# A change to a kernel

A Trainium2 kernel in Tile for eight cores. Each change is traced through the code before it is run; then its result is given, and at the end why.

## The inputs

From the reference program:

~~~python
D_MODEL = 1024
BATCH = 1
SEQ = 2048
DEPTH = 1
CHUNK = 64
Q_BLOCK = 128
HEAD_DIM = 64
D_MIX = D_MODEL
A_HEADS = 8
A_WIDTH = A_HEADS * HEAD_DIM
A_KV_DIM = HEAD_DIM
IDX_HEADS = 4
IDX_DIM = 64
TOPK_MAX = 256
B_HEADS = 8
B_KV_HEADS = 2
B_GROUP = B_HEADS // B_KV_HEADS
B_WIDTH = B_HEADS * HEAD_DIM
WINDOW = 128
WIN_CHUNKS = WINDOW // CHUNK
N_ALIBI = A_HEADS + B_HEADS
ALPHA = (2 * DEPTH) ** 0.25
BETA = (8 * DEPTH) ** -0.25
LN_EPS = 1e-5
SPLITS = (A_WIDTH, A_KV_DIM, A_KV_DIM, A_WIDTH, IDX_HEADS * IDX_DIM, IDX_DIM, IDX_HEADS,
          B_WIDTH, B_KV_HEADS * HEAD_DIM, B_KV_HEADS * HEAD_DIM, B_WIDTH)
IN_COLS = sum(SPLITS)
V_SLICES = (2, 9)
kernel_name = "hybrid_dsa_swa_sink_deepnorm"
_drawn_inputs = setup_float32
def setup_float32(seed: int = 0) -> dict:
    key = jax.random.key(0)
    k_x, k_in, k_out, k_sink, k_g, k_b = jax.random.split(key, 6)
    x = jax.random.normal(k_x, (BATCH, SEQ, D_MODEL), jnp.float32)
    col_scale = np.concatenate([np.full((s,), BETA if i in V_SLICES else 1.0, np.float32)
                                for i, s in enumerate(SPLITS)])
    w_in = (jax.random.normal(k_in, (DEPTH, D_MODEL, IN_COLS), jnp.float32)
            * (D_MODEL ** -0.5) * jnp.asarray(col_scale))
    w_out = jax.random.normal(k_out, (DEPTH, D_MIX, D_MODEL), jnp.float32) * (D_MIX ** -0.5) * BETA
    sinks = jax.random.normal(k_sink, (DEPTH, B_HEADS), jnp.float32) * 0.5
    ln_g = 1.0 + 0.02 * jax.random.normal(k_g, (DEPTH, D_MODEL), jnp.float32)
    ln_b = 0.02 * jax.random.normal(k_b, (DEPTH, D_MODEL), jnp.float32)
    return {"x": x, "w_in": w_in, "w_out": w_out, "sinks": sinks, "ln_g": ln_g, "ln_b": ln_b}
def setup_float32(seed=0):
    import zlib
    import numpy as np
    out = dict(_drawn_inputs(seed))
    spreads = {}
    factors = {}
    for name, (base, spread) in spreads.items():
        noise = np.random.default_rng([zlib.crc32(name.encode()), seed]).standard_normal(out[name].shape)
        drawn = base * np.exp(spread * noise) if base else spread * noise
        out[name] = __import__('jax').numpy.asarray(drawn.astype(out[name].dtype))
    for name, factor in factors.items():
        out[name] = (out[name] * factor).astype(out[name].dtype)
    return out
def setup_inputs():
    return {k: jnp.asarray(v).astype(jnp.bfloat16) for k, v in setup_float32(0).items()}
~~~

## The kernel

This version passes the check below. Parts that the changes do not touch are left out, as marked.

~~~python
import math
from statistics import NormalDist
import numpy as np
import ml_dtypes
import concourse.bass as bass
import concourse.tile as tile
from concourse import mybir
from concourse.kernels.custom_comms.mesh import tile_mesh_einops_device
from concourse.libnrt import PhysicalAddress, get_dma_mask_from_physical
from concourse.replica_groups import logical_to_physical_core_id
BF = mybir.dt.bfloat16
F32 = mybir.dt.float32
ACTF = mybir.ActivationFunctionType
ALU = mybir.AluOpType
AX = mybir.AxisListType
bf = ml_dtypes.bfloat16
# ... lines 17 to 22 left out
SLOPES = np.array([2.0 ** (-8.0 * (i + 1) / 16) for i in range(16)], dtype=np.float32)
SLA, SLB = SLOPES[0::2], SLOPES[1::2]
ALPHA = float(2 ** 0.25)
NEG = -1e18
HO = [0, 2, 4, 6, 1, 3, 5, 7]
# ... lines 28 to 34 left out
def host_consts():
    ident = np.eye(128, dtype=np.float32)
# ... lines 37 to 41 left out
    T, j = q // 128, q % 128
    chunk = 16 * T + 15 - j // 8
    t0 = 64 * chunk + j % 8
# ... lines 45 to 60 left out
    e2 = np.zeros((8, 128, 8, 2, 8), np.float32)
    sl = np.arange(128)
    for r in range(8):
        for cd in range(2):
            for i in range(8):
                t = 64 * (1 - cd) + 8 * r + i
                d = np.maximum(sl - t, 0)
                e2[r, :, :, cd, i] = np.exp(-2.0 * sla[None, :] * d[:, None])
    eb = np.zeros((8, 128, 2, 4, 8), np.float32)
    for r in range(8):
        for i in range(8):
            d = np.abs(64 + 8 * r + i - sl)
            for hh in range(8):
                eb[r, :, hh // 4, hh % 4, i] = np.exp(-SLB[hh] * d)
    vis = np.zeros((128, 16), np.float32)
    for p in range(128):
        vis[p] = np.where(np.arange(16) <= 15 - p // 8, 0.0, NEG)
    nd = NormalDist()
    tab = np.zeros((128, 9, 2), np.float32)
    for t in range(2):
        nk = 1024 * (t + 1)
        for p in range(128):
# ... lines 83 to 85 left out
            ah = 1.1 * math.sqrt(nk / (tg - 1.0) - 1.0)
            al = 1.1 * math.sqrt(max(nk / (n - tg) - 1.0, 0.01))
            z = nd.inv_cdf(1 - kr / n) if kr < n else -3.0
            fh = min(n * (1 - nd.cdf(ah)) - tg, -1.0)
            fl = max(n * (1 - nd.cdf(-al)) - tg, 1.0)
            tab[p, :, t] = [z, ah, -al, tg, -tg, -1e17 if n <= 256 else 1e38, fh, fl, nk / 2 - tg]
    tie = np.zeros((18, 2048), np.float32)
    tie[0] = -((s + 1) // 128 * 128)
    tie[1] = -((s + 1) % 128)
    tsel = np.zeros((18, 128), np.float32)
    tsel[0:2] = EPSZ
    for c in range(16):
        tie[2 + c] = np.where(s // 64 > 16 + c, NEG, 0.0)
        tsel[2 + c, 8 * (15 - c):8 * (15 - c) + 8] = 1.0
# ... lines 100 to 109 stand in the diff
    x, w_in, w_out = ins["x"][0], ins["w_in"][0], ins["w_out"][0]
    out = outs[0][0]
    ov = out.rearrange("(t c r i) d -> t c i r d", t=2, c=16, r=8, i=8)
    oh = out.rearrange("(t c p) d -> t c p d", t=2, c=16)
    SYNC = mybir.DependencyInfo(mybir.DependencyClass.Sync, mybir.DependencyReason.DATA)
    with (
        tc.sbuf_pool(name="pers", bufs=1) as P,
        tc.sbuf_pool(name="work", bufs=2) as W,
        tc.sbuf_pool(name="work1", bufs=1) as W1,
        tc.psum_pool(name="psa", bufs=2) as PSA,
        tc.psum_pool(name="psl", bufs=2) as PSL,
        tc.psum_pool(name="pso", bufs=1) as PSO,
        nc.allow_low_precision("bf16"),
    ):
        def psa():
            return PSA.tile([128, 512], F32, name="ps")
        def psl():
            return PSL.tile([128, 2, 512], F32, name="pl")
        def psbf():
            t = PSA.tile([128, 512], F32, name="ps")
# ... lines 130 to 139 left out
        ident = P.tile([128, 128], BF, name="ident")
        perm = P.tile([128, 128], BF, name="perm")
        nc.sync.dma_start(out=ident[:], in_=C["ident"][:, :])
        pid = nc.sync.partition_id()
        nc.sync.dma_start(out=xk, in_=x[bass.ds(pid * 256, 256), :].rearrange("(a p) d -> p a d", p=128))
        w_qi, _ = loadw("w_qi", 1152, 324)
        w_kv, _ = loadw("w_kv", 512, 128, 4096)
        nc.sync.dma_start(out=perm[:], in_=C["perm"][:, :])
        xq = P.tile([128, 2, 1024], BF, name="xq")
        xv = x.rearrange("(t c r i) d -> t r c i d", t=2, c=16, r=8, i=8)
        for t in range(2):
            nc.sync.dma_start(out=xq[:, t, :], in_=xv[t, bass.ds(pid, 1), :, :, :])
        w_kb, _ = loadw("w_kb", 1988, 256, 5120)
        e2 = P.tile([128, 8, 16], BF, name="e2")
        eb = P.tile([128, 64], BF, name="eb")
        qa = P.tile([128, 8, 256], BF, name="qa")
        R1 = P.tile([128, 8, 2, 256], BF, name="R1")
        nc.sync.dma_start(out=R1[64:72, :, 1, :], in_=C["alk"].rearrange("a (r c) -> a r c", r=8))
        nc.sync.dma_start(out=qa[64:72, :, :], in_=C["alq"][bass.ds(pid, 1), :, :].rearrange("o a (h q) -> (o a) h q", h=8))
# ... lines 159 to 161 left out
        bulk = []
        def loadbig(c0):
            u, o = WOFF[c0]
            v = big[u][:, o:o + 4096].rearrange("p (k c) -> p k c", k=8)
            bulk.append(nc.sync.dma_start(out=v, in_=wv[:, :, c0:c0 + 512]))
            return v
        w_qa = loadbig(0)
        first_bulk = bulk.pop()
        w_gb = loadbig(2244)
        w_ga = loadbig(640)
        w_qb = loadbig(1476)
        bulk.append(nc.sync.dma_start(out=e2[:], in_=C["e2"][bass.ds(pid, 1), :, :].rearrange("o p (h c) -> (o p) h c", h=8)))
# ... lines 174 to 179 stand in the diff
        lg = P.tile([128, 1024], BF, name="lg")
        lb = P.tile([128, 1024], BF, name="lb")
        bulk.append(nc.sync.dma_start(out=lg[:], in_=ins["ln_g"][0:1, :].broadcast_to([128, 1024])))
        bulk.append(nc.sync.dma_start(out=lb[:], in_=ins["ln_b"][0:1, :].broadcast_to([128, 1024])))
        vis = P.tile([128, 16], F32, name="vis")
        nc.gpsimd.dma_start(out=vis[:], in_=C["vis"][:, :])
        tab = P.tile([128, 9, 2], F32, name="tab")
        nc.gpsimd.dma_start(out=tab[:], in_=C["tab"].rearrange("p (c t) -> p c t", t=2))
        sm = P.tile([128, 11], F32, name="sm")
        nc.gpsimd.dma_start(out=sm[:], in_=C["sm"][:, :])
        tsel = P.tile([128, 128], BF, name="tsel")
        nc.vector.memset(tsel[:], 0.0)
        nc.gpsimd.dma_start(out=tsel[0:18, :], in_=C["tsel"][:, :])
        tie = P.tile([128, 2048], BF, name="tie")
        nc.vector.memset(tie[:], 0.0)
        nc.gpsimd.dma_start(out=tie[0:18, :], in_=C["tie"][:, :])
# ... lines 196 to 201 stand in the diff
        fuel = P.tile([128, 512], BF, name="fuel")
        nc.vector.memset(fuel[:], 0.0)
        def keep_warm(n, ps):
            for _ in range(n):
                nc.tensor.matmul(ps, lhsT=fuel[:, 0:128], rhs=fuel[:], start=True, stop=True)
        keep_warm(10, psa()[:])
        xkT = early[:, 2048:4096].rearrange("p (k c) -> p k c", k=8)
        xqT = P.tile([128, 8, 256], BF, name="xqT")
        def xpose(src, dst, idn):
# ... lines 211 to 219 left out
        def projT(ps, lhs, rhs):
            for k in range(8):
                nc.tensor.matmul(ps, lhsT=lhs(k), rhs=rhs[:, k, :], start=(k == 0), stop=(k == 7))
        xpose(xk, xkT, ident)
        S1 = P.tile([64, 2, 256], BF, name="S1")
        nc.gpsimd.memset(R1[64:128, :, 0, :], 0.0)
        ps = psa()
        projT(ps[0:64, 0:256], lambda k: w_qi[:, k, 256:320], xkT)
        projT(ps[0:64, 256:512], lambda k: w_kv[:, k, 0:64], xkT)
        s1 = nc.vector.tensor_copy(S1[:].rearrange("p a c -> p (a c)"), ps[0:64, :])
        S2 = P.tile([128, 648], BF, name="S2")
        R2 = P.tile([128, 8, 648], BF, name="R2")
        with tc.collective(replica_groups=GROUP, shared_outs=[R1[0:64]], sems=1) as cg:
            n1 = cg.remote_dma_broadcast_einops(R1[0:64].rearrange("p r a c -> p r (a c)"), S1[:].rearrange("p a c -> p (a c)"),
                                                remote_sem=cg.sems[0], repeat="R p f -> S p R f")
            xpose(xq, xqT, perm)
            ps = psa()
            projT(ps[:, 0:256], lambda k: w_kb[:, k, 0:128], xkT)
            nc.scalar.copy(S2[:, 0:256], ps[:, 0:256])
# ... lines 239 to 242 left out
            for t in (1, 0):
                ps = psa()
# ... lines 245 to 248 left out
                for h in range(4):
                    eng = nc.vector if t == 1 else nc.gpsimd
                    dgi = eng.tensor_scalar(dg[:, t, h, :], ident[:], wi[:, t, h:h + 1], None, ALU.mult)
                    if t == 1 and h == 0:
                        tc.add_manual_dep(first_bulk.ins, dgi.ins.name, SYNC, reason="behind the first exchange")
# ... lines 254 to 257 left out
            for m in range(2):
                ps = psa()
# ... lines 260 to 262 left out
            cg.wait_inc(cg.sems[0], n1, acquire=[R1[0:64]])
        def values_proj():
            for a in range(2):
                ps = psa()
# ... lines 267 to 277 left out
        def exchange2():
            with tc.collective(replica_groups=GROUP, shared_outs=[R2[:]], sems=1) as cg:
                n2 = cg.remote_dma_broadcast_einops(R2[:], S2[:], remote_sem=cg.sems[0], repeat="R p f -> S p R f")
                cg.wait_inc(cg.sems[0], n2, acquire=[R2[:]])
        def va_blk(b):
            o = 256 + 196 * (b % 2)
            return R2[:, b // 2, o:o + 65]
# ... lines 285 to 287 left out
        NK = [1024, 2048]
        Sc = [P.tile([128, NK[t]], F32, name="Sc%d" % t) for t in range(2)]
# ... lines 290 to 304 left out
        def score_sum(t, sc, R):
            ps = psa()
# ... lines 307 to 320 left out
        def evict_qa(po, u, v, eng):
            eng(qa[0:64, 4 * u + 2 * v:4 * u + 2 * v + 2, :], po[64 * u:64 * u + 64, v].rearrange("p (b q) -> p b q", b=2), 0.125)
        qb = P.tile([128, 32, 2, 4, 8], BF, name="qb")
        nc.gpsimd.memset(qb[0:64, :, 1], 0.0)
        nc.gpsimd.memset(qb[64:128, :, 0], 0.0)
        def wide():
            return PSO.tile([128, 2, 512], F32, name="O")
        def proj_qb():
            po = wide()
            proj_heads(po, w_qb)
            return po
        def proj_heads(po, w):
            for m in range(4):
                projT(po[:, m // 2, 256 * (m % 2):256 * (m % 2) + 256], lambda k: w[:, k, 128 * m:128 * m + 128], xqA)
        def evict_qb(po, kv, u, eng):
            eng(qb[64 * kv:64 * kv + 64, :, kv, u::2, :].rearrange("p c m i -> p m c i"),
                po[64 * u:64 * u + 64, kv, :].rearrange("p (m c i) -> p m c i", m=2, i=8), 0.125)
        gA = P.tile([128, 2, 512], BF, name="gA")
        gB = P.tile([128, 4, 256], BF, name="gB")
        silus = []
        def proj_ga():
            po = wide()
            for t in range(2):
                for k in range(8):
                    nc.tensor.matmul(po[:, t, :], lhsT=xqT[:, k, 128 * t:128 * t + 128], rhs=w_ga[:, k, :],
                                     start=(k == 0), stop=(k == 7))
            return po
        def silu(dst, po):
            silus.append(nc.scalar.activation(dst[:].rearrange("p a b -> p (a b)"), po[:].rearrange("p a b -> p (a b)"), ACTF.Silu))
        def cs(n):
            return n
        Pb = P.tile([128, 32, 64], BF, name="Pb")
        ones = P.tile([128, 64], BF, name="ones")
        nc.gpsimd.memset(ones[:], 1.0)
        vbS = P.tile([128, 16, 128], BF, name="vbS")
        def shift_vb():
            for a in range(2):
                o = 256 + 196 * a + 65
                nc.gpsimd.dma_start(out=vbS[64:128].rearrange("p (r a) d -> p a r d", a=2)[:, a],
                                    in_=R2[0:64, :, o:o + 128])
            nc.gpsimd.memset(vbS[0:64, 0, :], 0.0)
            nc.gpsimd.dma_start(out=vbS[0:64].rearrange("p (r a) d -> p a r d", a=2)[:, 1],
                                in_=R2[64:128, :, 256 + 65:256 + 65 + 128])
            nc.gpsimd.dma_start(out=vbS[0:64].rearrange("p (r a) d -> p a r d", a=2)[:, 0, 1:8],
                                in_=R2[64:128, 0:7, 452 + 65:452 + 65 + 128])
        yB = P.tile([128, 32, 4, 8], BF, name="yB")
        es = P.tile([128, 4], F32, name="es")
        def window_logits(g):
            ps = psa()
            for u in range(8):
                n = 8 * g + u
                c = cs(n)
                if c == 0:
                    nc.tensor.matmul(ps[:, 64 * u:64 * u + 64], lhsT=R2[:, 0, 0:128], rhs=qb[:, n],
                                     start=True, stop=True)
                    continue
                s0 = 64 * (c - 1)
                r0, o0 = s0 // 256, s0 % 256
                if o0 + 128 <= 256:
                    nc.tensor.matmul(ps[:, 64 * u:64 * u + 64], lhsT=R2[:, r0, o0:o0 + 128], rhs=qb[:, n],
                                     start=True, stop=True)
                else:
                    nc.tensor.matmul(ps[0:64, 64 * u:64 * u + 64], lhsT=R2[:, r0, 192:256], rhs=qb[:, n],
                                     start=True, stop=True)
                    nc.tensor.matmul(ps[64:128, 64 * u:64 * u + 64], lhsT=R2[:, r0 + 1, 0:64], rhs=qb[:, n],
                                     start=True, stop=True)
            return ps
        def window_exp(g, ps):
            pe_ = W.tile([128, 8, 64], BF, name="pe_")
            nc.scalar.activation(pe_[:].rearrange("p a b -> p (a b)"), ps[:], ACTF.Exp)
            nc.gpsimd.tensor_tensor(Pb[:, 8 * g:8 * g + 8, :], pe_[:], eb[:].unsqueeze(1).broadcast_to([128, 8, 64]),
                                    ALU.mult)
        def window_first():
            ps0 = wide()[:, 0, :]
            nc.tensor.matmul(ps0[64:128, 0:64], lhsT=R2[:, 0, 0:64], rhs=qb[:, 0], start=True, stop=True)
            return ps0
        def window_first_exp(ps0):
            nc.gpsimd.memset(Pb[0:64, 0, :], 0.0)
            pe0 = W1.tile([128, 64], BF, name="pe0")
            nc.scalar.activation(pe0[64:128, :], ps0[64:128, 0:64], ACTF.Exp)
            nc.gpsimd.tensor_tensor(Pb[64:128, 0, :], pe0[64:128, :], eb[64:128, :], ALU.mult)
        def window_sums(g, po, pl):
            for u in range(16):
                n = 16 * g + u
                c = cs(n)
                for kv in range(2):
                    if c % 2 == 1:
                        vv = vb_blk((c - 1) // 2, kv)
                    else:
                        vv = vbS[:, c // 2, 64 * kv:64 * kv + 64]
                    for w in range(2):
                        nc.tensor.matmul(po[64 * w:64 * w + 64, 32 * u + 16 * kv:32 * u + 16 * kv + 16], lhsT=vv,
                                         rhs=Pb[:, n, 32 * kv:32 * kv + 32].rearrange("p (m w i) -> p w m i", w=2, i=8)[:, w],
                                         start=True, stop=True, skip_group_check=True)
            for w in range(2):
                nc.tensor.matmul(pl[64 * w:64 * w + 64, :], lhsT=ones[:],
                                 rhs=Pb[:, 16 * g:16 * g + 16, :].rearrange("p n (m w i) -> p w n m i", w=2, i=8)[:, w],
                                 start=True, stop=True, skip_group_check=True)
# ... lines 419 to 427 stand in the diff
            nc.scalar.activation(rc[:], rc[:], ACTF.Exp, scale=-1.0)
        def window_out(g, w):
            tmp = W1.tile([128, 512], F32, name="tmp")
            nc.vector.scalar_tensor_tensor(tmp[:], w[0], 1.0 / ALPHA, w[3][:], ALU.mult, ALU.mult)
            nc.gpsimd.tensor_tensor(yB[:, 16 * g:16 * g + 16],
                                    tmp[:].rearrange("p (c j i) -> p c j i", j=4, i=8),
                                    gB[:, :, 128 * g:128 * g + 128].rearrange("p j (c i) -> p c j i", i=8), ALU.mult)
        PB = [P.tile([128, 7168], BF, name="early"), P.tile([128, 4096], BF, name="big0"),
              P.tile([128, 4096], BF, name="big1"), P.tile([128, 8192], BF, name="big2")]
# ... lines 437 to 445 left out
        def Pv(t, b):
            u, o = off[t, b]
            return PB[u][:, o:o + 8 * NQ[t][b]].rearrange("p (h q) -> p h q", h=8)
        def attn_logits(t, b, masked):
            nq = NQ[t][b]
            ps2 = psl()
            for g in range(2):
                lv = ps2[:, g, 0:4 * nq].rearrange("p (h q) -> p h q", h=4)
                nc.tensor.matmul(lv, lhsT=R1[0:72, b // 2, 1, 128 * (b % 2):128 * (b % 2) + 128],
                                 rhs=qa[0:72, 4 * g:4 * g + 4, 128 * t:128 * t + nq], start=True, stop=not masked)
                if masked:
                    nc.tensor.matmul(lv, lhsT=sel[t][:, 128 * b:128 * b + 128], rhs=hide[:, :, 0:nq], start=False, stop=True)
            return ps2
        def attn_exp(t, b, ps2):
            nq = NQ[t][b]
            nc.scalar.activation(Pv(t, b).rearrange("p (g h) q -> p g (h q)", g=2), ps2[:, :, 0:4 * nq], ACTF.Exp)
            if b >= 8 * t:
                nc.gpsimd.tensor_tensor(Pv(t, b)[:, :, nq - 16:nq], Pv(t, b)[:, :, nq - 16:nq], e2[:], ALU.mult)
        I32 = mybir.dt.int32
# ... lines 465 to 471 left out
        V = nc.vector
        TT = V.tensor_tensor
        def st(name, shape, dt=F32):
            return P.tile([128] + shape, dt, name=name)[:]
        LH = st("LH", [2, 2, 2])
        X = [st("X%d" % u, [2, 2]) for u in range(2)]
        E = st("E", [2, 2])
# ... lines 479 to 525 left out
        def search_init(lin, HP, LN):
# ... lines 527 to 538 left out
            TT(c2, LH[:, 1, 0, :], LH[:, 0, 0, :], ALU.subtract)
            V.tensor_scalar(c2, c2, 0.05, None, ALU.mult)
            TT(c1, LH[:, 0, 0, :], c2, ALU.add)
            TT(c2, LH[:, 1, 0, :], c2, ALU.subtract)
            TT(c1, c1, lin[:, 0, :], ALU.max)
            TT(X[0][:, 0, :], c1, c2, ALU.min)
        def remember(it):
            x_ = X[it % 2]
            TT(e_, x_[:, 1, :], x_[:, 1, :], ALU.mult)
            V.tensor_scalar(m3, e_, 16.0, None, ALU.is_le)
            V.copy_predicated(E, m3.unsqueeze(1).broadcast_to([128, 2, 2]), x_)
        def search_pass(it, bg):
            x_, xn = X[it % 2], X[(it + 1) % 2]
            f = x_[:, 1, :]
            count(x_)
            if it > 0:
                xp = X[(it - 1) % 2]
                TT(e_, xp[:, 1, :], xp[:, 1, :], ALU.mult)
                bg()
                V.tensor_scalar(m3, e_, 16.0, None, ALU.is_le)
                V.tensor_scalar(LH[:, :, 1, :], LH[:, :, 1, :], GAM, None, ALU.mult)
                V.copy_predicated(E, m3.unsqueeze(1).broadcast_to([128, 2, 2]), xp)
            TT(f[:, 0:1], cA, tab[:, 4, 0:1], ALU.add)
            V.scalar_tensor_tensor(f[:, 1:2], cS, -0.5, tab[:, 8, 1:2], ALU.mult, ALU.add)
            if it < NP - 1:
                V.tensor_scalar(m2[:, 0, :], f, 0.0, None, ALU.is_gt)
                V.tensor_scalar(m2[:, 1, :], f, 0.0, None, ALU.is_le)
                V.copy_predicated(LH, m2.unsqueeze(2).broadcast_to([128, 2, 2, 2]),
                                  x_.unsqueeze(1).broadcast_to([128, 2, 2, 2]))
                interpolate(xn[:, 0, :])
            else:
                remember(it)
        sel = [P.tile([128, NK[t]], BF, name="sel%d" % t) for t in range(2)]
        NM = 7
        mT = P.tile([128, NM, 128], BF, name="mT")
        Wt = [P.tile([128, NK[t]], F32, name="Wt%d" % t) for t in range(2)]
        cat = P.tile([128, 2, 9], F32, name="cat")
        nE = st("nE", [2])
        c16 = P.tile([128, 16], F32, name="c16")
# ... lines 578 to 588 stand in the diff
                V.tensor_scalar(sel[t][:, sl], Sc[t][:, sl], T, None, ALU.is_lt)
        def mask_T():
            pt = psl()[:, 0, :].bitcast(BF).rearrange("p (k c) -> p k c", k=8)
            for b in range(NM):
                nc.tensor.transpose(pt[:, b, :], sel[1][:, 128 * b:128 * b + 128], ident[:])
            V.tensor_scalar(mT[:], pt[:, 0:NM, :], -1.0, 1.0, ALU.mult, ALU.add)
        def attn_mult(b):
            TT(Pv(1, b), Pv(1, b), mT[:, b, :].unsqueeze(1).broadcast_to([128, 8, 128]), ALU.mult)
        def attn_pv(t, O, b, start, stop):
            nq = NQ[t][b]
            for p_, h in enumerate(HO):
                nc.tensor.matmul(O[h // 4][0:nq, 65 * (h % 4):65 * (h % 4) + 65], lhsT=Pv(t, b)[:, p_, :],
# ... lines 601 to 619 stand in the diff
                nc.tensor.matmul(po[n2], lhsT=ident[:], rhs=xq[:, t, sl], start=True, stop=False)
                for k in range(4):
                    nc.tensor.matmul(po[n2], lhsT=yBT[t][:, k, :], rhs=wo[:, 4 + k, sl], start=False, stop=False)
        def out_transpose(ygs, pl):
            pts, yTs = [], []
            for g in range(2):
                pt = pl[:, g, :].bitcast(BF).rearrange("p (k c) -> p k c", k=8)
                for k in range(2):
                    nc.tensor.transpose(pt[:, k, :], ygs[g][:, 128 * k:128 * k + 128], perm[:])
                pts.append(pt)
            for g in range(2):
                yT = W1.tile([128, 2, 128], BF, name="yT%d" % g)
                nc.scalar.copy(yT[:], pts[g][:, 0:2, :])
                yTs.append(yT)
            return yTs
        def out_second(po, yTs):
            for g in range(2):
                for n2 in range(2):
                    for k in range(2):
                        nc.tensor.matmul(po[n2], lhsT=yTs[g][:, k, :], rhs=wo[:, 2 * g + k, 512 * n2:512 * n2 + 512],
                                         start=False, stop=(g == 1 and k == 1))
        def layer_norm(t, po):
            sd = W.tile([128, 2, 6], F32, name="sd")
            for n2 in range(2):
                V.bn_stats(sd[:, n2, :], po[n2])
            mv = W.tile([128, 2], F32, name="mv")
            V.bn_aggr(mv[:], sd[:])
            rs = W.tile([128, 1], F32, name="rs")
            after_table(nc.scalar.activation(rs[:], mv[:, 1:2], ACTF.Ln, bias=zc[:, 3:4]))
            nc.scalar.activation(rs[:], rs[:], ACTF.Exp, scale=-0.5)
            nm = W.tile([128, 1], F32, name="nm")
            V.scalar_tensor_tensor(nm[:], mv[:, 0:1], -1.0, rs[:], ALU.mult, ALU.mult)
            yn = [W1.tile([128, 512], BF, name="yn%d" % u) for u in range(2)]
            yo = [W.tile([128, 512], BF, name="yo%d" % u) for u in range(2)]
            for n2 in range(2):
                sl = slice(512 * n2, 512 * n2 + 512)
                nc.scalar.activation(yn[n2][:], po[n2], ACTF.Identity, bias=nm[:], scale=rs[:])
                TT(yn[n2][:], yn[n2][:], lg[:, sl], ALU.mult)
                TT(yo[n2][:], yn[n2][:], lb[:, sl], ALU.add)
            return yo
        def ship(t, yo, cc):
            evs = [every[t][u][:, :, :, :] for u in range(2)]
            for arm in tc.SwitchCoreId([mybir.EngineType.Pool, mybir.EngineType.SP], n=512):
# ... lines 663 to 674 left out
                else:
                    to = PhysicalAddress.from_phys(phys[0], node_id=arm.node_id_4)
                    for u in range(2):
                        cc.remote_dma(every[t][u][:, rank - 1, :, :], yo[u][:], remote_sem=cc.sems[2 * t + u], pid=to.pnc,
                                      routing_id=to.rid, dma_engine_mask=masks[rank])
        yBT = [P.tile([128, 4, 128], BF, name="yBT%d" % t) for t in range(2)]
# ... lines 681 to 686 left out
        def load_table():
            p = nc.scalar.preload_act_table_set("natural_log_exp_and_others")
            for i in silus:
                tc.add_manual_dep(p.ins, i.ins.name, NOSYNC, reason="tables")
            table.append(p)
        def after_table(i):
            tc.add_manual_dep(i.ins, table[0].ins.name, NOSYNC, reason="tables")
        with tc.manual_schedule(engines={ENG.PE, ENG.DVE, ENG.Activation}):
            order = [(1, 0), (1, 1), (0, 0), (0, 1), (1, 2), (1, 3)]
            Rs, L, S, WL = {}, {}, {}, {}
            for n, (t, sc) in enumerate(order):
                Rs[n], f = score_dots(t, sc)
                if n == 0:
                    for d in bulk:
                        tc.add_manual_dep(d.ins, f.ins.name, SYNC, reason="bulk loads behind the first exchange")
# ... lines 702 to 715 left out
            gb_ = psl()
            proj_heads(gb_, w_gb)
            S["q"] = psl()
            proj_heads(S["q"], w_qb)
            ga_ = proj_ga()
            search_init(*sst)
            def before(it):
                if it == 1:
                    S["qa"] = psl()
                    proj_qa(S["qa"])
# ... lines 726 to 729 left out
                elif it == 5:
                    L[0] = attn_logits(1, 0, False)
                    L[1] = attn_logits(1, 1, False)
            mul, mulv = nc.scalar.mul, V.tensor_scalar_mul
            def acts(it):
                if it == 0:
                    silu(gB, gb_)
                elif it == 1:
                    evict_qb(S["q"], 1, 0, mul)
                    evict_qb(S["q"], 1, 1, mul)
                    evict_qb(S["q"], 0, 0, mul)
                elif it == 2:
                    silu(gA, ga_)
                    load_table()
                elif it == 3:
                    window_exp(0, WL[0])
                    WL[2] = window_logits(2)
                    window_first_exp(WL["f"])
                    window_exp(1, WL[1])
                    WL[3] = window_logits(3)
                    evict_qa(S["qa"], 0, 0, mul)
# ... lines 751 to 757 stand in the diff
                elif it == 5:
                    attn_exp(1, 0, L[0])
                    L[2] = attn_logits(1, 2, False)
                    window_recip(S["w"])
                elif it == 6:
                    S["w1"] = window_sums(1, psa()[:], psa()[:])
                    attn_exp(1, 1, L[1])
                    L[3] = attn_logits(1, 3, False)
                    attn_exp(1, 2, L[2])
                    L[4] = attn_logits(1, 4, False)
                elif it == 7:
                    ww = wide()
                    S["po"] = [ww[:, 0, :], ww[:, 1, :]]
                    out_first(0, S["po"])
                    attn_exp(1, 3, L[3])
            def dves(it):
                if it == 2:
                    evict_qb(S["q"], 0, 1, mulv)
                elif it == 3:
                    evict_qa(S["qa"], 1, 0, mulv)
# ... lines 778 to 789 stand in the diff
                acts(it)
            V.tensor_scalar(nE, E[:, 0, :], -PEN, None, ALU.mult)
# ... lines 792 to 797 stand in the diff
                nc.gpsimd.tensor_tensor(Wt[1][:, sl], Sc[1][:, sl], Wt[1][:, sl], ALU.subtract)
            window_recip(S["w1"])
            V.max(cat[:, 0, 1:9], Wt[0][:])
            L[5] = attn_logits(1, 5, False)
            keep_warm(4, S["w1"][1])
            attn_exp(1, 4, L[4])
            L[6] = attn_logits(1, 6, False)
            attn_exp(1, 5, L[5])
            attn_exp(1, 6, L[6])
            extract_T(0)
            V.max(c16[:, 8:16], Wt[1][:, 1024:2048])
            window_out(1, S["w1"])
            wfin(1)
            V.max(c16[:, 0:8], Wt[1][:, 0:1024])
            V.max(cat[:, 1, 1:9], c16[:])
            extract_T(1)
            O = [psa()[:], psa()[:]]
            def masked(t, b):
                attn_exp(t, b, attn_logits(t, b, True))
            masked(0, 0)
            masked(0, 1)
            for b in range(2, 8):
                masked(0, b)
                attn_pv(0, O, b - 2, b == 2, False)
            mask_T()
# ... lines 823 to 828 stand in the diff
                for b in range(NM):
                    attn_mult(b)
                yT = out_transpose(yg, psl())
                masked(1, 9)
                masked(1, 10)
                out_second(S["po"], yT)
                O = [psa()[:], psa()[:]]
                seq = [0, 7, 1, 8, 2, 9, 3, 10, 4, 11, 5, 12, 6, 13, 14, 15]
                done = 0
                for b in range(11, 16):
                    masked(1, b)
# ... lines 840 to 845 stand in the diff
                out_first(1, po)
                for c in seq[done:]:
                    attn_pv(1, O, c, False, c == 15)
                tr = wide()
# ... lines 850 to 855 stand in the diff
~~~

## The check

Each version is built for the chip and then run in the instruction-level simulator with its race detector on. The run must end, and the outputs must be finite and agree with the reference within bounds. A version can fail by a data race, a semaphore race, a deadlock, NaN or inf, wrong values, a read of memory that it has not written, or a refusal by the build. The simulator fills memory that was never written with NaN and refuses most reads of bytes that still belong to an earlier tile. Tile gives a tile its slot at its first write; tiles of one tag take their slots in the order in which the code first writes them, while other ready work may be reordered; a deadlock over slots is found when the kernel is built.

## Change 1, to the kernel above

~~~diff
--- before.py
+++ after.py
@@ -100,10 +100,18 @@
     hide = np.zeros((128, 4, 128), np.float32)
     for q_ in range(128):
         hide[q_, :, q_] = -1e9
+    tq = np.zeros((8, 128, 2), np.float32)
+    ebl = np.zeros((8, 64, 128), np.float32)
+    for r in range(8):
+        tq[r, :, 0], tq[r, :, 1] = t0[0:128] + 8 * r, t0[128:256] + 8 * r
+        for hh in range(8):
+            for i in range(8):
+                ebl[r, 8 * hh + i] = -SLB[hh] * np.abs(64 + 8 * r + i - sl)
     sm = np.tile(np.array([1, -1, 0, 1, 2, 3, 4, 5, 6, 7, 8], np.float32)[None], (128, 1))
     return dict(ident=ident.astype(bf), perm=perm.astype(bf), alq=alq.reshape(8, 8, 2048).astype(bf), alk=alk.astype(bf),
                 e2=e2.reshape(8, 128, 128).astype(bf), eb=eb.reshape(8, 128, 64).astype(bf),
-                vis=vis, tab=tab.reshape(128, 18), tie=tie.astype(bf), tsel=tsel.astype(bf), hide=hide.reshape(128, 512).astype(bf), sm=sm)
+                vis=vis, tab=tab.reshape(128, 18), tie=tie.astype(bf), tsel=tsel.astype(bf), hide=hide.reshape(128, 512).astype(bf), sm=sm,
+                tq=tq, ebl=ebl, pos=s.astype(np.float32)[None])
 def kernel(tc, ins, outs):
     nc = tc.nc
     C = {k: nc.inline_tensor(v, name="cst_" + k) for k, v in host_consts().items()}
@@ -174,6 +182,10 @@
         bulk.append(nc.sync.dma_start(out=eb[:], in_=C["eb"][bass.ds(pid, 1), :, :].rearrange("o p c -> (o p) c")))
         hide = P.tile([128, 4, 128], BF, name="hide")
         bulk.append(nc.sync.dma_start(out=hide[:], in_=C["hide"].rearrange("p (a q) -> p a q", a=4)))
+        tq = P.tile([128, 2], F32, name="tq")
+        bulk.append(nc.sync.dma_start(out=tq[:], in_=C["tq"][bass.ds(pid, 1), :, :].rearrange("o p c -> (o p) c")))
+        ebl = P.tile([64, 128], F32, name="ebl")
+        bulk.append(nc.sync.dma_start(out=ebl[:], in_=C["ebl"][bass.ds(pid, 1), :, :].rearrange("o p c -> (o p) c")))
         wo = P.tile([128, 8, 1024], BF, name="wo")
         bulk.append(nc.sync.dma_start(out=wo[:, 0:4, :], in_=w_out[0:512, :].rearrange("(k p) c -> p k c", p=128)))
         bulk.append(nc.sync.dma_start(out=wo[:, 4:8, :], in_=w_out[512:1024, :].rearrange("(k p) c -> p k c", p=128)))
@@ -196,6 +208,18 @@
         sk = P.tile([128, 4], BF, name="sk")
         for u in range(2):
             nc.gpsimd.dma_start(out=sk[64 * u:64 * u + 64, :], in_=ins["sinks"][0:1, u::2].broadcast_to([64, 4]))
+        Z = P.tile([128, 2, 5], F32, name="Z")
+        skc = P.tile([128, 4], F32, name="skc")
+        skn = P.tile([128, 4], F32, name="skn")
+        onef = P.tile([128, 1], F32, name="onef")
+        nc.gpsimd.memset(onef[:], 1.0)
+        nc.gpsimd.tensor_scalar(skc[:], sk[:], -60.0, 40.0, ALU.max, ALU.min)
+        nc.gpsimd.tensor_tensor(skn[:], sk[:], skc[:], ALU.subtract)
+        nc.gpsimd.tensor_scalar(skn[:], skn[:], 0.0, None, ALU.not_equal)
+        for j in range(3):
+            nc.gpsimd.tensor_tensor(skn[:, 0:1], skn[:, 0:1], skn[:, j + 1:j + 2], ALU.add)
+        for t in range(2):
+            nc.gpsimd.tensor_copy(Z[:, t, 4:5], skn[:, 0:1])
         warm = P.tile([128, 1], F32, name="warm")
         nc.gpsimd.memset(warm[:], 0.0)
         nc.scalar.activation(warm[:], warm[:], ACTF.Silu)
@@ -419,9 +443,12 @@
             ls = W1.tile([128, 16, 4, 8], F32, name="ls")
             rc = W1.tile([128, 512], F32, name="rc")
             return po, pl, ls, rc
-        def window_ls(w):
-            nc.vector.tensor_tensor(w[2][:], w[1].rearrange("p (c j i) -> p c j i", j=4, i=8),
-                                    es[:].unsqueeze(1).unsqueeze(3).broadcast_to([128, 16, 4, 8]), ALU.add)
+        wsum = [P.tile([128, 1], F32, name="wsum%d" % t) for t in range(2)]
+        def window_ls(w, t):
+            nc.vector.scalar_tensor_tensor(w[2][:], w[1].rearrange("p (c j i) -> p c j i", j=4, i=8), 0.0,
+                                           es[:].unsqueeze(1).unsqueeze(3).broadcast_to([128, 16, 4, 8]), ALU.add, ALU.add,
+                                           accum_out=wsum[t][:])
+            nc.gpsimd.tensor_scalar(Z[:, t, 3:4], wsum[t][:], 1e19, None, ALU.is_gt)
         def window_recip(w):
             rc = w[3]
             after_table(nc.scalar.activation(rc[:], w[2][:].rearrange("p c j i -> p (c j i)"), ACTF.Ln))
@@ -578,11 +605,18 @@
         def pen(h):
             sl = slice(1024 * h, 1024 * h + 1024)
             nc.scalar.activation(Wt[1][:, sl], Sc[1][:, sl], ACTF.Relu, bias=nE[:, 1:2], scale=PEN)
+        jj, sb = st("jj", [2]), st("sb", [2])
+        def search_check():
+            nc.gpsimd.tensor_scalar(jj, E[:, 1, :], -1.0, 4.25, ALU.mult, ALU.add)
+            nc.gpsimd.tensor_scalar(jj, jj, 12582912.0, -12582912.0, ALU.add, ALU.add)
+            nc.gpsimd.tensor_tensor(sb, E[:, 1, :], E[:, 1, :], ALU.mult)
+            nc.gpsimd.tensor_scalar(sb, sb, 16.0, None, ALU.is_gt)
+            nc.gpsimd.tensor_tensor(sb, sb, tab[:, 5, :], ALU.mult)
+            nc.gpsimd.tensor_scalar(Z[:, :, 2], sb, 0.0, 1.0, ALU.max, ALU.min)
         def extract_T(t):
             V.tensor_copy(cat[:, t, 0:1], E[:, 0, t:t + 1])
-            jj, T, o9 = st("jj%d" % t, [1]), st("T%d" % t, [1]), st("o9%d" % t, [9])
-            V.tensor_scalar(jj, E[:, 1, t:t + 1], -1.0, 4.0, ALU.mult, ALU.add)
-            V.scalar_tensor_tensor(o9, sm[:, 2:11], jj, cat[:, t, :], ALU.is_equal, ALU.mult, accum_out=T)
+            T, o9 = st("T%d" % t, [1]), st("o9%d" % t, [9])
+            V.scalar_tensor_tensor(o9, sm[:, 2:11], jj[:, t:t + 1], cat[:, t, :], ALU.is_equal, ALU.mult, accum_out=T)
             TT(T, T, tab[:, 5, t:t + 1], ALU.min)
             for u in range(t + 1):
                 sl = slice(1024 * u, 1024 * u + 1024)
@@ -601,19 +635,113 @@
                                  rhs=va_blk(b), start=(start and h % 4 == 0), stop=stop,
                                  skip_group_check=True)
         every = [[nc.dram_tensor("every%d%d" % (t, u), [16, 7, 8, 512], BF) for u in range(2)] for t in range(2)]
+        lc = [P.tile([128, 8], F32, name="lc%d" % t) for t in range(2)]
+        flag = [P.tile([1, 1], I32, name="flag%d" % t) for t in range(2)]
+        junk4 = P.tile([128, 4], F32, name="junk4")
         def normalise(t, O):
             ygs = []
+            rl = W.tile([128, 8], F32, name="rl")
+            Ovs = [O[g][:, 0:260].rearrange("p (h e) -> p h e", e=65) for g in range(2)]
             for g in range(2):
-                rl = W.tile([128, 4], F32, name="rl%d" % g)
+                V.tensor_scalar(lc[t][:, 4 * g:4 * g + 4], Ovs[g][:, :, 64], 1e-30, 1e30, ALU.max, ALU.min)
+            V.reciprocal(rl[:], lc[t][:])
+            for g in range(2):
                 ya = W1.tile([128, 4, 64], F32, name="ya%d" % g)
                 yg = W.tile([128, 256], BF, name="yg%d" % g)
-                Ov = O[g][:, 0:260].rearrange("p (h e) -> p h e", e=65)
-                V.reciprocal(rl[:], Ov[:, :, 64])
-                TT(ya[:], Ov[:, :, 0:64], rl[:].unsqueeze(2).broadcast_to([128, 4, 64]), ALU.mult)
+                TT(ya[:], Ovs[g][:, :, 0:64], rl[:, 4 * g:4 * g + 4].unsqueeze(2).broadcast_to([128, 4, 64]), ALU.mult)
                 V.scalar_tensor_tensor(yg[:], ya[:].rearrange("p h e -> p (h e)"), 1.0 / ALPHA,
                                        gA[:, t, 256 * g:256 * g + 256], ALU.mult, ALU.mult)
                 ygs.append(yg)
+            for g in range(2):
+                V.scalar_tensor_tensor(junk4[:], Ovs[g][:, :, 64], 0.0, lc[t][:, 4 * g:4 * g + 4], ALU.add, ALU.not_equal,
+                                       accum_out=Z[:, t, g:g + 1])
             return ygs
+        def raise_flag(t, O):
+            ps = O[0][0:1, 300:305]
+            nc.tensor.matmul(ps, lhsT=onef[:], rhs=Z[:, t, :], start=True, stop=True, skip_group_check=True)
+            V.reduce_max(flag[t][:], ps, axis=AX.X)
+            return nc.values_load(flag[t][0:1, 0:1])
+        def recompute(t, po, Op, S_):
+            nk, nb, fl = NK[t], NK[t] // 128, "p a b -> p (a b)"
+            V.tensor_copy(Wt[t][:], Sc[t][:])
+            for _ in range(32):
+                V.max(c16[:, 0:8], Wt[t][:])
+                V.match_replace(out=Wt[t][:], in_to_replace=c16[:, 0:8], in_values=Wt[t][:], imm_value=-3e38)
+            V.tensor_scalar(sel[t][:], Wt[t][:], -1e38, None, ALU.is_gt)
+            V.scalar_tensor_tensor(sel[t][:], Sc[t][:], -1e17, sel[t][:], ALU.is_lt, ALU.max)
+            skb, skf = W1.tile([64, 1], BF, name="skb"), W1.tile([64, 1], F32, name="skf")
+            for hh in range(8):
+                nc.sync.dma_start(out=skb[8 * hh:8 * hh + 8, :], in_=ins["sinks"][0:1, hh:hh + 1].broadcast_to([8, 1]))
+            V.tensor_copy(skf[:], skb[:])
+            Lw = Wt[1][0:64, 0:512].rearrange("p (c s) -> p c s", c=4)
+            Pw = PB[0][0:64, 0:512].rearrange("p (c s) -> p c s", c=4)
+            mw, lw, ew = (W1.tile([64, 4], F32, name=n) for n in ("mw", "lw", "ew"))
+            tr_ = S_[:, 1, :].bitcast(BF).rearrange("p (k c) -> p k c", c=64)
+            def b4(v):
+                return v[:].unsqueeze(2).broadcast_to([64, 4, 128])
+            for n0 in range(16 * t, 16 * t + 16, 4):
+                for u in range(4):
+                    n = n0 + u
+                    k0 = 64 * (n - 1)
+                    for hf in range(2):
+                        kk = max(k0 + 64 * hf, 0)
+                        nc.tensor.matmul(S_[0:64, 0, 128 * u + 64 * hf:128 * u + 64 * hf + 64],
+                                         lhsT=qb[:, n].rearrange("p a b c -> p (a b c)"),
+                                         rhs=R2[:, kk // 256, kk % 256:kk % 256 + 64], start=True, stop=True,
+                                         skip_group_check=True)
+                TT(Lw, S_[0:64, 0, :].rearrange("p (c s) -> p c s", c=4), ebl[:].unsqueeze(1).broadcast_to([64, 4, 128]), ALU.add)
+                if n0 == 0:
+                    V.memset(Lw[:, 0, 0:64], -1e30)
+                V.reduce_max(mw[:], Lw, axis=AX.X)
+                V.tensor_scalar(mw[:], mw[:], skf[:], None, ALU.max)
+                TT(Lw, Lw, b4(mw), ALU.subtract)
+                nc.scalar.activation(Lw, Lw, ACTF.Exp)
+                nc.scalar.activation(ew[:], mw[:], ACTF.Exp, bias=skf[:], scale=-1.0)
+                V.reduce_sum(lw[:], Lw, axis=AX.X)
+                TT(lw[:], lw[:], ew[:], ALU.add)
+                V.reciprocal(lw[:], lw[:])
+                TT(Pw, Lw, b4(lw), ALU.mult)
+                for u in range(4):
+                    nc.tensor.transpose(tr_[:, u, :], Pw[:, u, :], ident[0:64, 0:64])
+                V.tensor_copy(Pb[:, n0:n0 + 4, :], tr_[:, 0:4, :])
+            window_sums(t, S_[:, 0, :], S_[:, 1, :])
+            V.scalar_tensor_tensor(yB[:, 16 * t:16 * t + 16], S_[:, 0, :].rearrange("p (c j i) -> p c j i", j=4, i=8), 1.0 / ALPHA,
+                                   gB[:, :, 128 * t:128 * t + 128].rearrange("p j (c i) -> p c j i", i=8), ALU.mult, ALU.mult)
+            V.tensor_copy(yBT[t][:].rearrange("p j (c i) -> p j c i", i=8),
+                          yB[:, 16 * t:16 * t + 16].rearrange("p c j i -> p j c i"))
+            out_first(t, po)
+            D = Wt[0][:] if t == 0 else Sc[1][:]
+            L = Wt[1][:, 0:nk]
+            nc.sync.dma_start(out=D, in_=C["pos"][0:1, 0:nk].broadcast_to([128, nk]))
+            V.tensor_scalar(D, D, tq[:, t:t + 1], 0.0, ALU.subtract, ALU.abs_max)
+            Pn = PB[0][:, 0:nk]
+            PT = PB[0][:, 2048:2048 + nk].rearrange("p (b q) -> p b q", q=128)
+            ygs = [W.tile([128, 256], BF, name="yg%d" % g) for g in range(2)]
+            mx, l1 = W1.tile([128, 1], F32, name="mx"), W1.tile([128, 1], F32, name="l1")
+            for h in range(8):
+                for u in range(t + 1):
+                    sl = slice(1024 * u, 1024 * u + 1024)
+                    for v in range(2):
+                        nc.tensor.matmul(S_[:, v, :], lhsT=qa[0:64, HO.index(h), 128 * t:128 * t + 128],
+                                         rhs=R1[0:64, 4 * u + 2 * v:4 * u + 2 * v + 2, 1, :], start=True, stop=True)
+                    V.scalar_tensor_tensor(L[:, sl], D[:, sl], -float(SLA[h]), S_[:].rearrange(fl), ALU.mult, ALU.add)
+                V.scalar_tensor_tensor(L, sel[t][:], -1e30, L, ALU.mult, ALU.add)
+                V.reduce_max(mx[:], L, axis=AX.X)
+                V.tensor_scalar(mx[:], mx[:], -1.0, None, ALU.mult)
+                nc.scalar.activation(Pn, L, ACTF.Exp, bias=mx[:], accum_out=l1[:])
+                trs = S_[:].rearrange(fl).bitcast(BF).rearrange("p (k c) -> p k c", c=128)
+                for b in range(nb):
+                    nc.tensor.transpose(trs[:, b, :], Pn[:, 128 * b:128 * b + 128], ident[:])
+                V.tensor_copy(PT, trs[:, 0:nb, :])
+                oh_ = Op[:, 64 * h:64 * h + 64]
+                for b in range(nb):
+                    nc.tensor.matmul(oh_, lhsT=PT[:, b, :], rhs=va_blk(b)[:, 0:64], start=(b == 0), stop=(b == nb - 1),
+                                     skip_group_check=True)
+                V.reciprocal(l1[:], l1[:])
+                V.tensor_scalar(l1[:], l1[:], 1.0 / ALPHA, None, ALU.mult)
+                V.scalar_tensor_tensor(ygs[h // 4][:, 64 * (h % 4):64 * (h % 4) + 64], oh_, l1[:],
+                                       gA[:, t, 64 * h:64 * h + 64], ALU.mult, ALU.mult)
+            out_second(po, out_transpose(ygs, S_))
         def out_first(t, po):
             for n2 in range(2):
                 sl = slice(512 * n2, 512 * n2 + 512)
@@ -751,7 +879,7 @@
                 elif it == 4:
                     ww = wide()
                     S["w"] = window_sums(0, ww[:, 0, :], ww[:, 1, :])
-                    after_table(nc.scalar.activation(es[:], sk[:], ACTF.Exp))
+                    after_table(nc.scalar.activation(es[:], skc[:], ACTF.Exp))
                     window_exp(2, WL[2])
                     window_exp(3, WL[3])
                     evict_qa(S["qa"], 0, 1, mul)
@@ -778,12 +906,12 @@
                 elif it == 4:
                     evict_qa(S["qa"], 1, 1, mulv)
                 elif it == 5:
-                    window_ls(S["w"])
+                    window_ls(S["w"], 0)
                 elif it == 6:
                     window_out(0, S["w"])
                     wfin(0)
                 elif it == 7:
-                    window_ls(S["w1"])
+                    window_ls(S["w1"], 1)
             for it in range(NP):
                 before(it)
                 search_pass(it, lambda: dves(it))
@@ -792,6 +920,7 @@
             V.tensor_scalar(Wt[0][:], Sc[0][:], E[:, 0, 0:1], -1e30, ALU.is_ge, ALU.mult)
             pen(1)
             pen(0)
+            search_check()
             TT(Wt[0][:], Sc[0][:], Wt[0][:], ALU.add)
             for h in (1, 0):
                 sl = slice(1024 * h, 1024 * h + 1024)
@@ -823,6 +952,7 @@
             attn_pv(0, O, 6, False, False)
             attn_pv(0, O, 7, False, True)
             yg = normalise(0, O)
+            bad0 = raise_flag(0, O)
             with tc.collective(replica_groups=GROUP, shared_outs=[e[:, :, :, :] for ee in every for e in ee], sems=4) as cc:
                 masked(1, 7)
                 masked(1, 8)
@@ -840,6 +970,8 @@
                     for c in seq[done:done + 2]:
                         attn_pv(1, O, c, c == 0, False)
                     done += 2
+                with tc.If(bad0 > 0):
+                    recompute(0, S["po"], psl()[:, 0, :], psl())
                 yo = layer_norm(0, S["po"])
                 ship(0, yo, cc)
                 po = [psl()[:, 0, :], psl()[:, 0, :]]
@@ -850,6 +982,9 @@
                 yg = normalise(1, O)
                 keep_warm(2, tr[:, 0, :])
                 yT = out_transpose(yg, wide())
+                bad1 = raise_flag(1, O)
                 out_second(po, yT)
+                with tc.If(bad1 > 0):
+                    recompute(1, po, psa()[:], wide())
                 yo = layer_norm(1, po)
                 ship(1, yo, cc)
~~~

### Trace

1. Hunks in order.
- Host: adds `tq` [8,128,2], `ebl` [8,64,128], `pos` [1,2048], all fp32.
- Loads: SBUF tiles `tq` and `ebl`, appended to `bulk`.
- Sinks: `Z` [128,2,5], `skc`, `skn`, `onef`, on GpSimd.
- `window_ls(w, t)`: `tensor_tensor` becomes `scalar_tensor_tensor` with `accum_out`; a GpSimd compare fills `Z[:, t, 3:4]`.
- `search_check`: `jj`, `sb`, `Z[:, :, 2]`; `extract_T` uses the shared `jj`.
- `normalise`: clamped `lc`, one reciprocal, `Z[:, t, 0:2]`.
- `raise_flag`: fp32 matmul into columns 300:305 of `O[0]`, int32 reduction, register load.
- `recompute`: fallback under `tc.If`, using psl, psa and wide tiles.
- Calls: `skc` for `es`, the new `window_ls` arguments, `search_check()`, two flags, two Ifs.

2. Host names. `t0[0:128] + 8 * r` uses the 256-entry token table. `s` is the 2048-long position vector used by `tie[0]`, so `pos` is [1,2048]. `sl` is `np.arange(128)`, and `ebl[r, 8*hh+i]` takes 128 values. The DMA shapes agree: `C["tq"][pid]` gives [128,2] and `C["ebl"][pid]` gives [64,128].

3. Is every byte of `Z` written before the flag matmul reads `rhs=Z[:, t, :]`? Column 4 comes from `nc.gpsimd.tensor_copy(Z[:, t, 4:5], skn[:, 0:1])` for both t. Column 3 comes from `window_ls` at it 5 (t=0) and it 7 (t=1). Column 2 comes from `search_check` for both t. Columns 0 and 1 come from the loop over g in `normalise(t, O)`, called just before. All five are covered, and Tile orders GpSimd and DVE writes against the PE read.

4. Sinks. `sk` is filled in two 64-partition DMAs. With sinks near 0.5 times a normal, clamping to [-60, 40] changes nothing, so `skn` is 0 and `es = exp(skc)` is unchanged. No PSUM operand reaches GpSimd here.

5. Search check. For integer f, 4.25 - f plus and minus 12582912 in fp32 rounds to 4 - f: f = 0 gives 4, f = 4 gives 0, f = -4 gives 8. These match `sm[:, 2:11]` = 0..8, as before. `sb` times `tab[:, 5, :]` is 0, 1e38 or -1e17, clamped to 0 or 1. `search_check()` stands after the passes and before `extract_T(0)`, so `jj` is written before its read. The initial value of `E` is in left-out lines, so whether a row stays unconverged is not visible.

6. Flag matmul. Does `start=True` on `O[0]`'s bank damage the attention sums? As the Trainium skill's PSUM page states, it clears has_written bits over the bank and quadrant, not data. The last accumulation, `attn_pv(0, O, 7, False, True)`, is already issued, and for t=1 `c == 15` is too. Columns 300:305 lie beyond 260. Output [1,5], lhsT [128,1] and rhs [128,5] agree. The sum is 0 for ordinary data, since `lc` equals the denominator unless it leaves 1e-30..1e30.

7. Slots. PSA has 2 banks, PSL 4, PSO 2: all 8. At the first If, `S["po"]` holds PSO, the new `O` holds PSA, and the psl tiles of earlier masked blocks have been consumed by `attn_exp`; two psl tiles fit. At the second, `po` holds both PSL slots, `O` is finished after `raise_flag(1, O)`, and `wide()` follows an `out_transpose` whose copies are done. `yg0/yg1` have two slots; `yT0/yT1` have one, consumed by the preceding `out_second`. No cycle appears.

8. Does the fallback at t=0 overwrite live data? It writes `PB[0][:, 0:3072]` while `attn_pv(1, ...)` still has blocks of `seq[done:]` to read. The offsets `off[t, b]` are left out. It matters only if the flag is raised.

9. Operand legality in the fallback, which is built even if not taken. `L` takes D from SBUF and S_ from PSUM: one PSUM input. The normalising multiply takes `oh_` from PSUM and `gA` from SBUF. The 16 transposes into `trs` put 8 in each bank. For n=0, `max(k0 + 64*hf, 0)` gives 0 twice, in range. These hold.

10. Pattern ranks of the new `scalar_tensor_tensor` calls. In `window_ls` the second tensor is `es[:].unsqueeze(1).unsqueeze(3).broadcast_to([128, 16, 4, 8])`: free steps 0, 1, 0 with counts 16, 4, 8. No two neighbours merge, so three free dimensions are needed. The old line carried this as `tensor_tensor`. The Trainium skill's scalar-operand page says that layout has three 3-D patterns and no immediate; instructions are 64 bytes. One pattern is a 4-byte start and three 16-bit step/count pairs, about 16 bytes, so three take 48. The remaining 16 must hold opcode, waits, dtypes and channels.

11. Does an instruction with an immediate fit those three patterns? `scalar_tensor_tensor` adds the fp32 immediate 0.0 and a second op. Two free dimensions per pattern (12 bytes each, 36 in all) leave room; three do not appear to. The exact layout is not given, so this is inferred. The printed `scalar_tensor_tensor` calls of the old code are flat, among them `tmp[:]` with `w[3][:]`, `yg[:]` through "p h e -> p (h e)", and `f[:, 1:2]`. The three-dimensional multiply by gB in `window_out` is a separate `tensor_tensor`.

12. The fallback repeats the shape: `V.scalar_tensor_tensor(yB[:, 16 * t:16 * t + 16], ...)` takes gB as "p c j i", steps 8, 256, 1 with counts 16, 4, 8. That does not merge either. `junk4` needs one free dimension and is safe.

13. Remaining: SBUF growth is a few KiB at most, and the total cannot be formed. How a branch inside a manually scheduled region is treated is not traced here.

14. Weighing. The data path with flags at zero keeps the old values, and no unordered access or unwritten read was found. The fault met first, if it is one, is the three-dimensional broadcast moved to an instruction with an immediate, which would stop the build on every schedule; the branch inside the manual region adds some build risk. An unconverged row entering the fallback is a lesser risk. The forecast is a refusal by the build, with the layout limit inferred rather than stated.

Verdict before the run: the build refuses it (chance of passing: 46 in 100).

### Result

The version was refused by the build.

~~~text
AssertionError: tensor_scalar on nc.gpsimd: op0=not_equal and op1=bypass must each be one of bypass, add, subtract, mult, max, min, is_equal, is_gt, is_ge, is_le, is_lt, the Pool engine's TENSOR_SCALAR op set (neuron-cc: NCC_IXCG966 "Instruction engine check failed (Pool)"; a bit-vector op pair is a Vector-engine-only form there, NCC_IBIR766). not_equal and the bit-vector ops run on nc.vector.tensor_scalar; divide, pow, mod and abs_max on neither engine's tensor_scalar
~~~

## Trying a fix

The message refuses a `tensor_scalar` on `nc.gpsimd` whose op0 is `not_equal` and whose op1 is bypass. Only one printed line has that pair: `nc.gpsimd.tensor_scalar(skn[:], skn[:], 0.0, None, ALU.not_equal)`, added by the change to mark clamped sinks. Step 4 of the trace checked its values, not its operation. A repair can supply 1 for a non-zero difference and 0 otherwise. `(x == 0) == 0` does so with two listed operations, and leaves the chain on one engine. The message also names `abs_max` as legal on neither engine's `tensor_scalar`, and `recompute` uses it: `V.tensor_scalar(D, D, tq[:, t:t + 1], 0.0, ALU.subtract, ALU.abs_max)`. The fallback is built even when it is not taken. There a subtraction followed by the larger of D and -D supplies the distance.

~~~diff
--- before.py
+++ after.py
@@ -216,5 +216,5 @@
         nc.gpsimd.tensor_scalar(skc[:], sk[:], -60.0, 40.0, ALU.max, ALU.min)
         nc.gpsimd.tensor_tensor(skn[:], sk[:], skc[:], ALU.subtract)
-        nc.gpsimd.tensor_scalar(skn[:], skn[:], 0.0, None, ALU.not_equal)
+        nc.gpsimd.tensor_scalar(skn[:], skn[:], 0.0, 0.0, ALU.is_equal, ALU.is_equal)
         for j in range(3):
             nc.gpsimd.tensor_tensor(skn[:, 0:1], skn[:, 0:1], skn[:, j + 1:j + 2], ALU.add)
@@ -714,5 +714,6 @@
             L = Wt[1][:, 0:nk]
             nc.sync.dma_start(out=D, in_=C["pos"][0:1, 0:nk].broadcast_to([128, nk]))
-            V.tensor_scalar(D, D, tq[:, t:t + 1], 0.0, ALU.subtract, ALU.abs_max)
+            V.tensor_scalar(D, D, tq[:, t:t + 1], None, ALU.subtract)
+            V.scalar_tensor_tensor(D, D, -1.0, D, ALU.mult, ALU.max)
             Pn = PB[0][:, 0:nk]
             PT = PB[0][:, 2048:2048 + nk].rearrange("p (b q) -> p b q", q=128)
~~~

Both operations of the sink test are now in the message's list, and the distance uses subtract, mult and max. Equal sinks still give 0, so the flags keep their values. No tile is added. The risk lies in what the first refusal hid: the broadcast in `window_ls` and the gate operand in `recompute` may have too many dimensions for `scalar_tensor_tensor`, and the branches, the register loads and the SBUF total have not yet been tried. Chance of passing: 50 in 100.

The patched version was refused by the build.

~~~text
AssertionError: scalar_tensor_tensor: in1 lowers to [[4, 128], [0, 16], [1, 4], [0, 8]], which has 3 free dimensions of more than one element; the compiler back end takes at most two besides the partition dimension (contiguous dimensions merge: slice or rearrange the operand so that they do, or issue one scalar_tensor_tensor per outer index) (the compiler back end: "ScalarTensorTensor instruction requires 2D or 3D inputs")
~~~

### A second try, on top of the first

The first fault is gone: the build now passes the sink test and stops at another one that it hid. The message's `in1` has free counts 16, 4, 8 with steps 0, 1, 0. That is the broadcast of `es` in `window_ls`, and steps 10 and 11 of the trace name it. A `scalar_tensor_tensor` takes at most two unmerged free dimensions. The old `tensor_tensor` carried this pattern, so it can write `ls` again, with a flat `reduce_sum` supplying `wsum[t]` for the same compare. Step 12 names the second place: in `recompute` the rearranged gB operand has counts 16, 4, 8 and steps 8, 256, 1. One instruction for each of the four j leaves counts 16 and 8 at most in all three operands. Splitting `window_ls` that way would yield several partial sums to add.

~~~diff
--- before.py
+++ after.py
@@ -446,7 +446,7 @@
         wsum = [P.tile([128, 1], F32, name="wsum%d" % t) for t in range(2)]
         def window_ls(w, t):
-            nc.vector.scalar_tensor_tensor(w[2][:], w[1].rearrange("p (c j i) -> p c j i", j=4, i=8), 0.0,
-                                           es[:].unsqueeze(1).unsqueeze(3).broadcast_to([128, 16, 4, 8]), ALU.add, ALU.add,
-                                           accum_out=wsum[t][:])
+            nc.vector.tensor_tensor(w[2][:], w[1].rearrange("p (c j i) -> p c j i", j=4, i=8),
+                                    es[:].unsqueeze(1).unsqueeze(3).broadcast_to([128, 16, 4, 8]), ALU.add)
+            nc.vector.reduce_sum(wsum[t][:], w[2][:].rearrange("p c j i -> p (c j i)"), axis=AX.X)
             nc.gpsimd.tensor_scalar(Z[:, t, 3:4], wsum[t][:], 1e19, None, ALU.is_gt)
         def window_recip(w):
@@ -706,6 +706,8 @@
                 V.tensor_copy(Pb[:, n0:n0 + 4, :], tr_[:, 0:4, :])
             window_sums(t, S_[:, 0, :], S_[:, 1, :])
-            V.scalar_tensor_tensor(yB[:, 16 * t:16 * t + 16], S_[:, 0, :].rearrange("p (c j i) -> p c j i", j=4, i=8), 1.0 / ALPHA,
-                                   gB[:, :, 128 * t:128 * t + 128].rearrange("p j (c i) -> p c j i", i=8), ALU.mult, ALU.mult)
+            for j in range(4):
+                V.scalar_tensor_tensor(yB[:, 16 * t:16 * t + 16, j, :],
+                                       S_[:, 0, :].rearrange("p (c j i) -> p c j i", j=4, i=8)[:, :, j, :], 1.0 / ALPHA,
+                                       gB[:, j, 128 * t:128 * t + 128].rearrange("p (c i) -> p c i", i=8), ALU.mult, ALU.mult)
             V.tensor_copy(yBT[t][:].rearrange("p j (c i) -> p j c i", i=8),
                           yB[:, 16 * t:16 * t + 16].rearrange("p c j i -> p j c i"))
~~~

`window_ls` has its old addition back and a one-dimensional sum of the 512 results, and each gate product in `recompute` has two free dimensions. The same 512 elements of yB are written, and no tile is added. What remains is what the build has not reached: the int32 reduction and register load of the flag, the two branches inside the manual schedule, the slots and the SBUF total. Any one of them could still end the run, so the forecast is close to even. Chance of passing: 50 in 100.

The patched version passed the check.

The pass confirms that the build accepts the patched version and that its outputs agree in the simulator; it was not run on a chip. The patch cures the faults for the check. `window_ls` gives up its fused sum for a separate `reduce_sum`; all flags stay. No run tested the distance rewrite or the yB split alone, and no result shows that the fallback was entered, so its values are not proven.

## Why change 1 failed

The first rule comes from the first message: both ops of a Pool `tensor_scalar` must be in its listed set. No operation outside it stood there before the change, in the printed lines. The build met that line first, while tracing the sink block, ahead of the search and attention code.

The second rule comes from the second message: the back end takes at most two free dimensions of more than one element in a `scalar_tensor_tensor` operand, after contiguous ones merge. Before the change the broadcast of `es` stood in a `tensor_tensor`, and the printed `scalar_tensor_tensor` calls kept within two. The change broke both rules independently.

The two messages also bear on two lines of the fallback. Its absolute distance used an op that the first message allows on neither engine's `tensor_scalar`, and its gate product broke the dimension limit. Neither line was met by a run before it was mended.

On a chip. The build refuses this version, so no program exists and nothing reaches a chip.

The trace in hindsight. The refusal was forecast, but the message that came first had another cause. Steps 10 to 12 found a real fault: the second message bears out that `window_ls` has one free dimension too many, as step 11 inferred. Step 14 is false only in placing it at "The fault met first": the sink block is traced before `window_ls` is called.

Step 4 passed that block with "No PSUM operand reaches GpSimd here", true but testing memory only, never the op. Step 9 closed "These hold" without testing abs_max. Step 11's remark that the printed `scalar_tensor_tensor` calls of the old code are flat is true, but alone it is no proof of the limit; the message is. Step 8 rested on left-out offsets, and its range `PB[0][:, 0:3072]` is too wide: at t=0 the fallback writes columns 0:1024 and 2048:3072 only.

To carry over. When a change adds `nc.gpsimd.tensor_scalar` calls, check each op0 and op1 against the Pool op set in the message, where not_equal is missing, and look for divide, pow, mod and abs_max on either engine's tensor_scalar, besides checking the operands' memories and shapes. When it adds a `scalar_tensor_tensor` or moves work to one, count each operand's free dimensions after merging: at most two.
